# A change to a kernel

A Trainium2 kernel in Tile. Each change is traced through the code before it is run; then its result is given, and at the end why.

## The inputs

From the reference program:

~~~python
D_MODEL = 1024
BATCH = 1
SEQ = 1024
DEPTH = 1
ML_H = 4
ML_HD = D_MODEL // 8
ML_W = ML_H * ML_HD
ML_CONV = 4
ML_CHUNK = 64
ATT_H = 8
ATT_KV = 2
ATT_HD = 64
ATT_W = ATT_H * ATT_HD
WINDOW = 128
ATT_BLOCK = WINDOW
ROPE_THETA = 10000.0
MIX_W = ML_W + ATT_W
IN_COLS = 4 * ML_W + 2 * ML_H + ATT_W + 2 * ATT_KV * ATT_HD
D_FF = 2816
FFN_CONV = 3
N_MOD = 6
RMS_EPS = 1e-6
kernel_name = "hybrid_mlstm_swa_convffn_layer"
_drawn_inputs = setup_inputs
def setup_inputs(seed: int = 0) -> dict:
    key = jax.random.key(seed)
    ks = jax.random.split(key, 24)
    f32 = jnp.float32
    nrm = lambda k, shp, s: jax.random.normal(k, shp, f32) * s
    gain = lambda k, shp: 1.0 + 0.05 * jax.random.normal(k, shp, f32)
    L = DEPTH
    f_bias = jnp.linspace(3.0, 6.0, ML_H, dtype=f32)[None, :] + nrm(ks[7], (L, ML_H), 0.1)
    return {
        "x": nrm(ks[0], (BATCH, SEQ, D_MODEL), 1.0),
        "c": nrm(ks[1], (BATCH, D_MODEL), 1.0),
        "w_ada": nrm(ks[2], (L, D_MODEL, N_MOD * D_MODEL), 0.5 * D_MODEL ** -0.5),
        "b_ada": nrm(ks[3], (L, N_MOD * D_MODEL), 0.02),
        "pre_mix_g": gain(ks[4], (L, D_MODEL)),
        "w_in": nrm(ks[5], (L, D_MODEL, IN_COLS), D_MODEL ** -0.5),
        "ml_conv_w": nrm(ks[6], (L, ML_CONV, 2 * ML_W), ML_CONV ** -0.5),
        "ml_conv_b": nrm(ks[8], (L, 2 * ML_W), 0.02),
        "ml_i_b": nrm(ks[9], (L, ML_H), 0.1),
        "ml_f_b": f_bias,
        "ml_norm_g": gain(ks[10], (L, ML_H, ML_HD)),
        "attn_sinks": nrm(ks[11], (L, ATT_H), 1.0),
        "attn_norm_g": gain(ks[12], (L, ATT_W)),
        "w_out": nrm(ks[13], (L, MIX_W, D_MODEL), MIX_W ** -0.5),
        "post_mix_g": gain(ks[14], (L, D_MODEL)),
        "pre_ffn_g": gain(ks[15], (L, D_MODEL)),
        "w_up": nrm(ks[16], (L, D_MODEL, 2 * D_FF), D_MODEL ** -0.5),
        "ffn_conv_w": nrm(ks[17], (L, FFN_CONV, 2 * D_FF), FFN_CONV ** -0.5),
        "ffn_conv_b": nrm(ks[18], (L, 2 * D_FF), 0.02),
        "w_down": nrm(ks[19], (L, D_FF, D_MODEL), D_FF ** -0.5),
        "post_ffn_g": gain(ks[20], (L, D_MODEL)),
    }
def setup_inputs(seed=0):
    import zlib
    import numpy as np
    out = dict(_drawn_inputs(seed))
    spreads = {}
    factors = {'pre_mix_g': 3.941,
     'ml_conv_b': 64.0,
     'ml_i_b': 200.0,
     'ml_norm_g': 7.908,
     'attn_sinks': 22.9,
     'attn_norm_g': 4.366,
     'post_mix_g': 4.058,
     'pre_ffn_g': 2.942,
     'ffn_conv_b': 7.449,
     'post_ffn_g': 4.208}
    for name, (base, spread) in spreads.items():
        noise = np.random.default_rng([zlib.crc32(name.encode()), seed]).standard_normal(out[name].shape)
        drawn = base * np.exp(spread * noise) if base else spread * noise
        out[name] = __import__('jax').numpy.asarray(drawn.astype(out[name].dtype))
    for name, factor in factors.items():
        out[name] = (out[name] * factor).astype(out[name].dtype)
    return out
~~~

## The kernel

This version passes the check below. Parts that the changes do not touch are left out, as marked.

~~~python
import math
from contextlib import ExitStack
import numpy as np
import concourse.bass as bass
import concourse.tile as tile
from concourse import mybir
from concourse._compat import with_exitstack
F32 = mybir.dt.float32
F32R = mybir.dt.float32r
AF = mybir.ActivationFunctionType
ALU = mybir.AluOpType
AX = mybir.AxisListType
PSUM = bass.MemoryType.PSUM
DRAM = bass.MemoryType.DRAM
P = 128
D = 1024
S = 1024
NB = S // P
KD = D // P
# ... lines 20 to 24 left out
EPS = 1e-6
NEG = -1e30
C_BADA = 0
C_PREMIX = C_BADA + 48
C_PREFFN = C_PREMIX + 8
# ... lines 30 to 36 left out
NCOL = C_FCB + 2 * NFF
K_ID = 0
K_COS = K_ID + 128
K_SIN = K_COS + 256
NCONST = K_SIN + 256
VG = 264
VW = HD + 2
ATT0 = ML_H * VW
MIXC = ATT0 + 512
@with_exitstack
def layer_kernel(
# ... lines 48 to 56 stand in the diff
    w_up: bass.AP,
    w_down: bass.AP,
    cols: bass.AP,
    rows: bass.AP,
    consts: bass.AP,
    out: bass.AP,
    dbg=None,
):
    nc = tc.nc
    V, A, G, T = nc.vector, nc.scalar, nc.gpsimd, nc.tensor
    def f(ap):
        return ap.bitcast(F32)
    def bc(ap, axis, shape):
        return ap.unsqueeze(axis).to_broadcast(shape)
    def split(hi, lo, src, eng=V):
        return A.copy(hi, src), eng.tensor_tensor(lo, src, f(hi), op=ALU.subtract)
    def mm3(ps, lh, ll, rh, rl, first, last):
        T.matmul(ps, lh, rh, start=first, stop=False)
        T.matmul(ps, lh, rl, start=False, stop=False)
        return T.matmul(ps, ll, rh, start=False, stop=last)
    def rstd_of(dst, ssq, n):
        G.tensor_scalar(dst, ssq, 1.0 / n, EPS, op0=ALU.mult, op1=ALU.add)
        G.tensor_tensor(dst, dst, neghalf[:, : dst.shape[1]], op=ALU.pow)
    cp = ctx.enter_context(tc.tile_pool(name="const", bufs=1))
    drp = ctx.enter_context(tc.tile_pool(name="scratch", bufs=1, space=DRAM))
    ident = cp.tile([P, P], F32, name="ident")
    cv = cp.tile([P, NCOL], F32, name="cv")
    rw = cp.tile([P, 16], F32, name="rw")
    ones = cp.tile([P, P], F32, name="ones")
    neghalf = cp.tile([P, 8], F32, name="neghalf")
    mod = cp.tile([P, 48], F32, name="mod")
    gains = cp.tile([P, 4, 8], F32, name="gains")
    nsink = cp.tile([P, 8], F32, name="nsink")
    g_mix, g_ffn, p_mix, p_ffn = (gains[:, i, :] for i in range(4))
    g_dram = drp.tile([2, D], F32, name="g_dram")
    u_dram = drp.tile([2, 32, P], F32, name="u_dram")
    x1_dram = drp.tile([S, D], F32, name="x1_dram")
    hp = ctx.enter_context(tc.tile_pool(name="hT", bufs=1))
    mixp = ctx.enter_context(tc.tile_pool(name="mix", bufs=1))
    wp = ctx.enter_context(tc.tile_pool(name="w", bufs=1))
    px = ctx.enter_context(tc.tile_pool(name="psum_x", bufs=1, space=PSUM))
    adap = tc.alloc_tile_pool(name="ada", bufs=1, side="right")
    py = tc.alloc_tile_pool(name="psum_y", bufs=1, space=PSUM)
    mm = lambda name: px.tile([P, 512], F32, tag="mm", bufs=2, name=name)
    pB = lambda name: px.tile([P, 512], F32, tag="B", bufs=2, name=name)
    pA = lambda name: py.tile([P, 512], F32, tag="A", bufs=2, name=name)
    pC = lambda name: py.tile([P, 512], F32, tag="C", bufs=2, name=name)
    def block_tile(b, name):
        return mixp.tile([P, MIXC], F32, tag=f"mix{b}", name=name)
    def transposed_pair(i, name):
        return tuple(hp.tile([P, KD, 512], F32R, tag=f"{part}{i}", name=f"{name}{part}{i}") for part in ("hi", "lo"))
    def w_raw(name):
        return wp.tile([P, 4 * VG], F32, tag="raw", bufs=3, name=name)
    def w_pair(name):
        return tuple(wp.tile([P, 4 * VG], F32R, tag=part, bufs=3, name=f"{name}{part}") for part in ("hi", "lo"))
    rests = {}
    def w_unit(src, w, name, engs=(V,), dst=None):
        raw = w_raw(f"{name}raw")
        nc.sync.dma_start(raw[:, :w], src)
        hi, lo = (dst or w_pair)(name)
        n = w // len(engs)
        for i, eng in enumerate(engs):
            s = slice(i * n, (i + 1) * n)
            rests[name] = split(hi[:, s], lo[:, s], raw[:, s], eng)[1]
        return hi, lo
    cb = adap.tile([P, D], F32, name="cb")
    ubk = adap.tile([P, 4 + S], F32, name="ubk")
    yp = tc.alloc_tile_pool(name="first_qk", bufs=1, side="right")
# ... lines 125 to 133 stand in the diff
    def ada_sum(j, w):
        return V.scalar_tensor_tensor(w, w, 0.5, cb, op0=ALU.mult, op1=ALU.mult, accum_out=mod[:, j : j + 1])
    def behind(dma, mm_):
        tc.add_manual_dep(dma.ins, mm_.ins.name, mybir.DependencyInfo(mybir.DependencyClass.Sync, mybir.DependencyReason.DATA), reason="load in step")
    def order(later, earlier):
        tc.add_manual_dep(later.ins, earlier.ins.name, mybir.DependencyInfo(mybir.DependencyClass.NoSync, mybir.DependencyReason.DATA), reason="order")
    def mod_shift(part, k0, k1):
        s = slice(8 * part + k0, 8 * part + k1)
        V.tensor_tensor(mod[:, s], mod[:, s], cv[:, C_BADA + 8 * part + k0 : C_BADA + 8 * part + k1], op=ALU.add)
    def mod_gain(dst, part, base, k0, k1, plus):
        mod_shift(part, k0, k1)
        V.scalar_tensor_tensor(
            dst[:, k0:k1], mod[:, 8 * part + k0 : 8 * part + k1], plus,
            cv[:, base + k0 : base + k1], op0=ALU.add, op1=ALU.mult,
        )
    units = []
    NU = 22
    def ensure(n):
        while len(units) < min(n, NU):
            u = len(units)
            if u in (4, 5):
                units.append(w_unit(w_vg[u - 4], 4 * VG, f"w{u}"))
            else:
                units.append(w_unit(w_in[u if u < 4 else u - 2], 1024, f"w{u}"))
    front = tc.manual_schedule()
    front.__enter__()
    hT = [transposed_pair(i, "hT") for i in range(2)]
# ... lines 161 to 179 stand in the diff
            raw = w_raw(f"w{u}raw")
            units.append(w_pair(f"w{u}"))
            first.append((raw, *units[u]))
        c = slice(512 * i, 512 * (i + 1))
        nc.sync.dma_start(first[u][0][:, c], w_in[u][:, c])
    def first_split(u, i):
# ... lines 186 to 200 stand in the diff
    ada_pair(1)
    first_load(0, 1)
# ... lines 203 to 295 stand in the diff
        if k and k + 3 < KD:
# ... lines 297 to 305 stand in the diff
        next(sums, None)
        if k == 0:
            for u in range(2):
                for do in first_split(u, 1):
                    do()
        ensure({1: 3, 3: 4}.get(k, 0))
    ada_left = list(range(16, 48))
    def ada_bg(pool, after=None):
        j = ada_left.pop(0)
        did = ada_sum(j, ada_load(j, pool.tile([P, D], F32, tag="w", bufs=2, name=f"ada{j}")))
# ... lines 316 to 318 left out
    def token_group(u, n, evac):
        (h0, l0), (h1, l1) = units[u], units[u + 1]
        uh = [h0[:, : 4 * n].rearrange("p (k n) -> p k n", k=4), h1[:, : 4 * n].rearrange("p (k n) -> p k n", k=4)]
        ul = [l0[:, : 4 * n].rearrange("p (k n) -> p k n", k=4), l1[:, : 4 * n].rearrange("p (k n) -> p k n", k=4)]
        pairs = [(b, h) for p in (0, NB - 2) for h in range(2) for b in (p, p + 1)]
        todo = pairs[:4] + [(b, h) for b in range(2, NB - 2) for h in range(2)] + pairs[4:]
        tiles = {}
        for b, h in todo:
            hi, lo = hT[b // 4]
            ts = slice((b % 4) * P, (b % 4 + 1) * P)
            if b not in tiles:
                tiles[b] = mm(f"tg{u}_{b}")
            ps = tiles[b]
            for k in range(4 * h, 4 * h + 4):
                ends[u, b] = mm3(ps[:, :n], hi[:, k, ts], lo[:, k, ts], uh[h][:, k % 4, :], ul[h][:, k % 4, :], k == 0, k == KD - 1)
            if h:
                evac(b, ps)
    pkv = [p(f"kv{i}") for i in range(2) for p in (pA, pC)]
    pv = [p(f"v{i}") for i in range(2) for p in (mm, pB)]
    def passes(k):
        if k == 0:
            return [(n, b) for t in range(2) for n in range(2) for b in range(4 * t, 4 * t + 4)]
        return [(n, b) for n in ((0, 1) if k < KD - 1 else (1, 0)) for b in range(NB)]
    for k in range(KD):
        h_chunk(k)
        for n, b in passes(k):
                hi, lo = hT[b // 4]
                ts = slice((b % 4) * P, (b % 4 + 1) * P)
                uh, ul = (part[:, (k % 4) * 256 : (k % 4 + 1) * 256] for part in units[2 * (k // 4) + n])
                ps = (pkv, pv)[n][b // 2][:, 256 * (b % 2) : 256 * (b % 2 + 1)]
                mm3(ps, hi[:, k, ts], lo[:, k, ts], uh, ul, k == 0 and b % 2 == 0, k == KD - 1 and b % 2 == 1)
    V.tensor_scalar(nsink, rw[:, 8:16], -1.0, None, op0=ALU.mult)
    front.__exit__(None, None, None)
    ap0.release()
    mix = [block_tile(b, f"mix{b}") for b in range(NB)]
    vscale = 0.25 / math.sqrt(HD)
    def mix_v(b):
        return mix[b][:, :ATT0].rearrange("p (h v) -> p h v", h=ML_H)
    def mix_chunk(b, k):
        return mix_v(b)[:, k, :HD] if k < ML_H else mix[b][:, ATT0 + (k - ML_H) * P : ATT0 + (k - ML_H + 1) * P]
    ap_ = tc.alloc_tile_pool(name="att", bufs=1, side="right")
    khi = ap_.tile([P, S], F32R, name="khi")
    klo = ap_.tile([P, S], F32R, name="klo")
    vat = ap_.tile([P, NB, 2, 65], F32, name="vat")
    G.memset(vat[:, :, :, 64:65], 1.0)
    trig = ap_.tile([P, 2, NB, 32], F32, name="trig")
# ... lines 365 to 367 left out
    def rope(dst, src, b, nh):
        cb_ = cos[:, b, :].unsqueeze(1).unsqueeze(1).to_broadcast([P, nh, 2, 32])
        sb_ = sin[:, b, :].unsqueeze(1).to_broadcast([P, nh, 32])
        ta = ap_.tile([P, 256], F32, tag="ra", bufs=2, name=f"ra{b}_{nh}")
        tb = ap_.tile([P, 256], F32, tag="rb", bufs=2, name=f"rb{b}_{nh}")
        ta = ta[:, : nh * 64].rearrange("p (h t f) -> p h t f", h=nh, t=2)
        tb = tb[:, : nh * 64].rearrange("p (h t f) -> p h t f", h=nh, t=2)
        V.tensor_tensor(ta, src, cb_, op=ALU.mult)
        V.tensor_tensor(tb[:, :, 0, :], src[:, :, 1, :], sb_, op=ALU.mult)
        V.tensor_tensor(tb[:, :, 1, :], src[:, :, 0, :], sb_, op=ALU.mult)
        G.tensor_tensor(dst[:, :, 0, :], ta[:, :, 0, :], tb[:, :, 0, :], op=ALU.subtract)
        G.tensor_tensor(dst[:, :, 1, :], ta[:, :, 1, :], tb[:, :, 1, :], op=ALU.add)
    krs = {}
    def k_turn(b):
        ps = pkv[b // 2][:, 256 * (b % 2) : 256 * (b % 2 + 1)]
# ... lines 383 to 385 left out
        A.copy(vat[:, b, :, :64], ps[:, P : 2 * P].rearrange("p (v d) -> p v d", v=2))
    def k_split(b):
        pk = pB(f"pk{b}")
        T.transpose(pk[:, :P], krs[b][:, :P], ident)
        ts = slice(b * P, (b + 1) * P)
        split(khi[:, ts], klo[:, ts], pk[:, :P])
    later = ap_.tile([P, P], F32, name="later")
    G.memset(later, 1.0)
    G.affine_select(later, later, pattern=[[1, P]], compare_op=ALU.is_ge, fill=0.0, base=-1, channel_multiplier=-1)
    rsta = cp.tile([P, NB], F32, name="rsta")
    marks = []
    def att_front(gi, b, ps):
        qr = ap_.tile([P, 256], F32, tag="qr", bufs=2, name=f"qr{gi}_{b}")
        rope(qr.rearrange("p (h t f) -> p h t f", h=4, t=2),
             ps[:, :256].rearrange("p (h t f) -> p h t f", h=4, t=2), b, 4)
        pq = pB(f"pq{gi}_{b}")
        for i in range(2):
            T.transpose(pq[:, i * P : (i + 1) * P], qr[:, i * P : (i + 1) * P], ident)
        qhi = ap_.tile([P, 256], F32R, tag="qhi", bufs=2, name=f"qhi{gi}_{b}")
        qlo = ap_.tile([P, 256], F32R, tag="qlo", bufs=2, name=f"qlo{gi}_{b}")
        A.activation(qhi, pq[:, :256], AF.Copy, scale=0.125)
        marks.append(V.scalar_tensor_tensor(qlo, pq[:, :256], 0.125, f(qhi), op0=ALU.mult, op1=ALU.subtract))
        ngm = ap_.tile([P, 4], F32, tag="ngm", bufs=3, name=f"ngm{gi}_{b}")
        mx = ap_.tile([P, 4], F32, tag="mx", bufs=3, name=f"mx{gi}_{b}")
        es = ap_.tile([P, 4], F32, tag="es", bufs=4, name=f"es{gi}_{b}")
        sinks = rw[:, 8:16].rearrange("p (v j) -> p j v", v=2)[:, 2 * gi : 2 * gi + 2, :]
        nsk = nsink.rearrange("p (v j) -> p j v", v=2)[:, 2 * gi : 2 * gi + 2, :]
        sm = ap_.tile([P, 4, P], F32, tag="sm", bufs=4, name=f"sm{gi}_{b}")
        kn = P if b == 0 else 2 * P
        ks = slice((b + 1) * P - kn, (b + 1) * P)
        pss = [pA(f"s{gi}_{b}_{v}")[:, : 2 * kn].rearrange("p (j k) -> p j k", j=2) for v in range(2)]
        for i in range(2):
            for n, (qt, kt) in enumerate(((qhi, khi), (qhi, klo), (qlo, khi))):
                for v in range(2):
                    r = slice(64 * v, 64 * v + 64)
                    T.matmul(pss[v][:, i, :], qt[r, i * P : (i + 1) * P], kt[r, ks], start=n == 0, stop=n == 2)
        smv = sm.rearrange("p (j v) k -> p v j k", v=2)
        for v in range(2):
            si = smv[:, v]
            if b == 0:
                A.copy(si, pss[v])
                G.affine_select(si, si, pattern=[[0, 2], [-1, P]], compare_op=ALU.is_ge, fill=NEG, base=0, channel_multiplier=1)
            else:
                A.copy(si, pss[v][:, :, P:])
                V.copy_predicated(si, bc(later.bitcast(mybir.dt.uint32), 1, [P, 2, P]), pss[v][:, :, :P])
        V.tensor_reduce(mx, sm, axis=AX.X, op=ALU.max)
        V.scalar_tensor_tensor(ngm.rearrange("p (j v) -> p j v", v=2), mx.rearrange("p (j v) -> p j v", v=2), -1.0, nsk, op0=ALU.mult, op1=ALU.min)
        for i in range(4):
            A.activation(sm[:, i, :], sm[:, i, :], AF.Exp, bias=ngm[:, i : i + 1])
# ... lines 435 to 437 left out
    def att_back(gi, b, sm, den):
        pt = pB(f"pt{gi}_{b}").rearrange("p (a b) -> p a b", a=4)
        for i in range(4):
            T.transpose(pt[:, i, :], sm[:, i, :], ident)
        pT = ap_.tile([P, 4, P], F32, tag="pT", bufs=4, name=f"pT{gi}_{b}")
        A.copy(pT, pt)
        pTs = [(pT, vat[:, max(b - 1, 0)])]
        if b:
            pN = ap_.tile([P, 4, P], F32, tag="pT", bufs=4, name=f"pN{gi}_{b}")
            G.affine_select(pN, pT, pattern=[[0, 4], [1, P]], compare_op=ALU.is_ge, fill=0.0, base=0, channel_multiplier=-1)
            G.affine_select(pT, pT, pattern=[[0, 4], [-1, P]], compare_op=ALU.is_ge, fill=0.0, base=-1, channel_multiplier=1)
# ... lines 449 to 461 left out
        if gi == 1:
            sq = ap_.tile([P, 4, P], F32, tag="sm", bufs=4, name=f"asq{b}")
# ... lines 464 to 511 left out
    R = 32
# ... lines 513 to 520 left out
    V.tensor_scalar(tB, tA, 2.0, None, op0=ALU.add)
    V.reciprocal(tB, tB)
    V.tensor_tensor(tA, tA, tB, op=ALU.mult)
    V.tensor_tensor(tB, tA, tA, op=ALU.mult)
# ... lines 525 to 527 left out
    V.scalar_tensor_tensor(tC, tC, 1.0, tA, op0=ALU.add, op1=ALU.mult)
    V.tensor_scalar(tA, gf_, 0.0, None, op0=ALU.min)
    V.scalar_tensor_tensor(tC, tC, -2.0, tA, op0=ALU.mult, op1=ALU.add)
    def gates_rows():
# ... lines 532 to 543 left out
        V.tensor_tensor(arow, irow, brow, op=ALU.subtract)
        V.tensor_tensor_scan(crow, arow, arow, NEG, op0=ALU.max, op1=ALU.max)
        t1 = cut(736, R)
        t2 = cut(768, R)
# ... lines 548 to 564 left out
        A.activation(erow, urow, AF.Exp, bias=mprev)
        for i, r in enumerate((urow, erow)):
            nc.sync.dma_start(u_dram[i], r)
        V.tensor_tensor(brow, urow, brow, op=ALU.subtract)
# ... lines 569 to 571 left out
        A.activation(wrow, arow, AF.Exp, bias=urow[:, P - 1 : P])
# ... lines 573 to 588 left out
    lp = tc.alloc_tile_pool(name="ml", bufs=1, side="right")
    def conv_chunk(u, ch, name):
        hi, lo = units[u]
        hi = hi[:, :1024].rearrange("p (k n) -> p k n", k=8)
        lo = lo[:, :1024].rearrange("p (k n) -> p k n", k=8)
        kind, h = name[0], ch % 4
        if kind == "q":
            ub = wp.tile([P, 4 + S], F32, tag="ub", bufs=1, name=f"ub{name}")
# ... lines 597 to 610 left out
        A.activation(z, y, AF.Tanh, scale=0.5)
        V.scalar_tensor_tensor(y, z, 1.0, y, op0=ALU.add, op1=ALU.mult)
        return y
    def ml_head(h, q, k):
        ub = lp.tile([P, 2, NB, P], F32, tag="U", bufs=2, name=f"U{h}")
# ... lines 616 to 623 left out
        for g in range(2):
# ... lines 625 to 634 left out
            for i in range(4):
                bs = slice((4 * g + i) * P, (4 * g + i + 1) * P)
                T.matmul(pS[:, i * P : (i + 1) * P], k[:, bs], q[:, bs], start=True, stop=True)
                T.transpose(pK[:, i * P : (i + 1) * P], k[:, bs], ident)
            sq = lp.tile([P, 4, P], F32, tag="sq", bufs=2, name=f"sq{h}_{g}")
# ... lines 640 to 706 left out
    def row_broadcast(i, name, after=None):
        t = wp.tile([P, 4 + S], F32, tag="ub", name=name)[:, :D]
# ... lines 709 to 717 left out
    for k in range(KD):
        raw = w_raw(f"woraw{k}")
        nc.sync.dma_start(raw[:, :D], w_out[k * P : (k + 1) * P, :])
        wo.append([op.tile([P, D], F32R, name=f"wo{part}{k}") for part in ("hi", "lo")])
        split(*wo[k], raw[:, :D], G if k % 2 == 0 else V)
    o_group(u + 2, 1)
    py = tc.alloc_tile_pool(name="psum_z", bufs=1, space=PSUM)
    pU = lambda name: py.tile([P, D], F32, tag="u", bufs=2, name=name)
    halves = [slice(512 * h, 512 * (h + 1)) for h in range(2)]
    ssb = cp.tile([P, 2, NB], F32, name="ssb")
    rsb = cp.tile([P, 2, NB], F32, name="rsb")
# ... lines 729 to 731 left out
    F = [hp.tile([P, KD, 512], F32, tag=tag, name=f"F{i}") for i, tag in enumerate(("hi1", "lo1"))]
    def mix_t(b):
        mhi, mlo = (t[:, :D].rearrange("p (a b) -> p a b", a=KD) for t in w_pair(f"mt{b}"))
        for h in range(2):
            ps = pB(f"mtp{b}_{h}")
            for i in range(4):
                k = 4 * h + i
                T.transpose(ps[:, i * P : (i + 1) * P], mix_chunk(b, k), ident)
            for i in range(4):
                k = 4 * h + i
                gc = cv[:, C_MIXG + k : C_MIXG + k + 1]
                A.activation(mhi[:, k, :], ps[:, i * P : (i + 1) * P], AF.Copy, scale=gc)
                V.scalar_tensor_tensor(mlo[:, k, :], ps[:, i * P : (i + 1) * P], gc, f(mhi[:, k, :]), op0=ALU.mult, op1=ALU.subtract)
# ... lines 745 to 751 left out
    def w_slot(n, name):
        if n < 2 * EARLY:
            tag = ("hi", "lo")[n % 2]
        elif n < 2 * EARLY + 5:
            tag = "hi"
        else:
# ... lines 758 to 762 left out
            tag = "hi"
        return wp.tile([P, 4 * VG], F32R, tag=tag, bufs=3, name=name)[:, :D].rearrange("p (a b) -> p a b", a=2)
    def up_raw(j, v, when=0):
        if (j, v, when) not in raws:
            raws[j, v, when] = w_raw(f"fu{j}_{v}_{when}")[:, :D]
            nc.sync.dma_start(raws[j, v, when], w_up[2 * j + v])
        return raws[j, v, when]
    def up_tees(j):
        if j not in tees:
            g, v = up_raw(j, 0), up_raw(j, 1)
            t12, t34 = (mixp.tile([P, MIXC], F32, tag=f"mix{3 + i}", name=f"T{j}_{i}") for i in range(2))
            t = [t12[:, :512], t12[:, 512:D], t34[:, :512], t34[:, 512:D]]
            b11, b21, b12, b22 = g[:, :512], g[:, 512:], v[:, :512], v[:, 512:]
            V.tensor_tensor(t[0], b12, b11, op=ALU.subtract)
            V.tensor_tensor(t[1], b22, t[0], op=ALU.subtract)
            V.tensor_tensor(t[2], b22, b12, op=ALU.subtract)
            V.tensor_tensor(t[3], b21, t[1], op=ALU.subtract)
            tees[j] = t
        return tees[j]
    def fensure(n):
        for at in range(len(wq), min(n, len(flat))):
# ... lines 784 to 793 left out
            w = w_slot(at, f"w{j}_{i}")
            splits.append(split(w[:, 0], w[:, 1], src))
            wq[j, i] = w
    def half_tiles(tag, name):
        t = mixp.tile([P, MIXC], F32, tag=tag, name=name)
        return t[:, :512], t[:, 512:D]
    PAIR = (("mix1", "mix2"), ("mix5", "mix6"), ("mix3", "mix4"), ("mix1", "mix2"))
    def pair_sums(b):
        ts = slice(b * P, (b + 1) * P)
        f11, f12, f21, f22 = F[0][:, :4, ts], F[0][:, 4:, ts], F[1][:, :4, ts], F[1][:, 4:, ts]
        s1, s2, s3, s4 = (t.rearrange("p (a b) -> p a b", a=4) for i in PAIR[b] for t in half_tiles(i, f"s{i}_{b}"))
        V.tensor_tensor(s1, f21, f22, op=ALU.add)
        V.tensor_tensor(s2, s1, f11, op=ALU.subtract)
        V.tensor_tensor(s3, f11, f21, op=ALU.subtract)
        V.tensor_tensor(s4, f12, s2, op=ALU.subtract)
        return s1, s2, s3, s4
    def rstd(dst, ssq):
        V.tensor_scalar(dst, ssq, 1.0 / D, EPS, op0=ALU.mult, op1=ALU.add)
        G.tensor_tensor(dst, dst, neghalf[:, :1], op=ALU.pow)
    sums = []
    mts = [mix_t(0)]
    for b in range(NB):
        if b + 1 < NB:
            mts.append(mix_t(b + 1))
        mhi, mlo = mts[b]
        if b >= NB - 3:
            fensure(2 * (b - NB + 4))
        xb = w_raw(f"xr{b}")[:, :D]
        nc.sync.dma_start(xb, x[b * P : (b + 1) * P, :])
        y = pU(f"y{b}")
        for cs in halves:
            for k in range(KD):
                mm3(y[:, cs], mhi[:, k, :], mlo[:, k, :], wo[k][0][:, cs], wo[k][1][:, cs], k == 0, k == KD - 1)
        m = 0 if b == 6 else b
        t = block_tile(m, f"t{b}")[:, :D]
        A.activation(t, y, AF.Square, accum_out=ssb[:, 0, b : b + 1])
        rstd(rsb[:, 0, b : b + 1], ssb[:, 0, b : b + 1])
        t = block_tile(m, f"ty{b}")[:, :D]
        V.scalar_tensor_tensor(t, y, rsb[:, 0, b : b + 1], g1b, op0=ALU.mult, op1=ALU.mult)
        V.tensor_tensor(xb, xb, t, op=ALU.add)
        nc.scalar.dma_start(x1_dram[b * P : (b + 1) * P, :], xb)
        t = block_tile(m, f"tq{b}")[:, :D]
        A.activation(t, xb, AF.Square, accum_out=ssb[:, 1, b : b + 1])
        rstd(rsb[:, 1, b : b + 1], ssb[:, 1, b : b + 1])
        t = block_tile(m, f"tn{b}")[:, :D]
        V.tensor_scalar(t, xb, rsb[:, 1, b : b + 1], None, op0=ALU.mult)
        ts = slice((b % 4) * P, (b % 4 + 1) * P)
        for h in range(2):
            ps = mm(f"ht{b}_{h}")
            th = t[:, 512 * h : 512 * (h + 1)]
            for i in range(4):
                T.transpose(ps[:, i * P : (i + 1) * P], th[:, i * P : (i + 1) * P], ident)
            for i in range(4):
                k = 4 * h + i
                e, src = F[b // 4][:, k, ts], ps[:, i * P : (i + 1) * P]
                if h == 0:
                    V.tensor_scalar(e, src, g_ffn[:, k : k + 1], mod[:, 24 + k : 25 + k], op0=ALU.mult, op1=ALU.add)
                else:
                    A.activation(e, src, AF.Identity, bias=mod[:, 24 + k : 25 + k], scale=g_ffn[:, k : k + 1])
            if b < 4:
                a = (A11, A12)[h]
                split(a[:, 0, :, ts], a[:, 1, :, ts], F[0][:, 4 * h : 4 * h + 4, ts])
# ... lines 856 to 861 stand in the diff
        ts = slice(b * P, (b + 1) * P)
        for s, dst in zip(sums[b], (S1, S2, S3, S4)):
            cast, rest = split(dst[:, 0, :, ts], dst[:, 1, :, ts], s)
            if b == 0:
                order(cast, splits[2 * EARLY - 1][0])
                order(rest, splits[2 * EARLY - 1][1])
    left = {1: A11, 2: A12, 3: S4, 5: S1, 6: S2, 7: S3}
    hist = []
    def up_product(ps, j, i, first, last):
        fensure(flat.index((j, i)) + 6)
        w, a = wq[j, i], left[i]
        for k in range(4):
            ks = slice(k * P, (k + 1) * P)
            st, en = first and k == 0, last and k == 3
            T.matmul(ps, w[:, 0, ks], a[:, 0, k, :], start=st, stop=False, skip_group_check=True)
            T.matmul(ps, w[:, 0, ks], a[:, 1, k, :], start=False, stop=False, skip_group_check=True)
            ends = T.matmul(ps, w[:, 1, ks], a[:, 0, k, :], start=False, stop=en, skip_group_check=True)
        hist.append(ends)
    def conv3(src, ch, t):
        w = lambda i: cv[:, C_FCW + 3 * ch + i : C_FCW + 3 * ch + i + 1]
        A.activation(t, src, AF.Identity, bias=cv[:, C_FCB + ch : C_FCB + ch + 1], scale=w(2))
        for tap in (1, 0):
            sh = 2 - tap
            V.scalar_tensor_tensor(t[:, sh:], src[:, : S - sh], w(tap), t[:, sh:], op0=ALU.mult, op1=ALU.add)
    NP = 11
    a_dram = drp.tile([7, NP, P, 512], F32, name="a_dram")
    PLANE = {1: 0, 7: 1, 2: 2, 4: 3, 5: 4, 6: 5, 3: 6}
    aT = {}
    def ff_tile(tag, name):
        pool, kw = (wp, dict(bufs=1)) if tag == "ub" else (wp, dict(bufs=3)) if tag == "lo" else (mixp, {})
        n = {"ub": 4 + S, "lo": 4 * VG}.get(tag, MIXC)
        return pool.tile([P, n], F32, tag=tag, name=name, **kw)[:, :D]
    gate_c = {}
    def up_early(j):
        ps = pB(f"e{j}")
        ug = ff_tile(("mix0", "ub", "lo", "lo")[j], f"ug{j}")
        up_product(ps, j, 1, True, True)
        A.copy(ug[:, 512:], ps)
        up_product(ps, j, 2, False, True)
# ... lines 901 to 907 stand in the diff
            ug = gate_c[j]
            T.matmul(px_, ident, ug[:, 512:], start=True, stop=True, skip_group_check=True)
        else:
            ug = ff_tile("mix0", f"ug{j}")
            pz = pB(f"Z{j}")
            up_product(px_, j, 1, True, True)
            A.copy(p1, px_)
            up_product(pz, j, 2, True, True)
            V.tensor_tensor(ug[:, :512], p1, pz, op=ALU.add)
        up_product(px_, j, 6, False, True)
        u2 = p1
        A.copy(u2, px_)
        up_product(py_, j, 5, True, True)
        A.copy(p5, py_)
        up_product(px_, j, 7, False, True)
        V.tensor_tensor(uv[:, 512:], p5, px_, op=ALU.add)
        up_product(py_, j, 3, False, True)
        V.tensor_tensor(uv[:, :512], u2, py_, op=ALU.add)
        up_product(px_, j, 4, False, True)
        A.copy(ug[:, 512:], px_)
        yv = ff_tile("mix5", f"yv{j}")
        yg = ff_tile("mix7" if j % 2 else ("mix6", "ub")[j // 2 % 2], f"yg{j}")
        conv3(uv, NFF + j, yv)
        conv3(ug, j, yg)
        A.activation(yg, yg, AF.Gelu_apprx_tanh)
        V.tensor_tensor(yg, yg, yv, op=ALU.mult)
        aT[j] = yg
        if j % 2:
# ... lines 936 to 938 left out
            tags = ("lo", "ub") if j == 1 else ("lo", "lo") if j < NFF - 1 else ("mix3", "mix4")
            s12, s4 = ff_tile(tags[0], f"s12_{r}"), ff_tile(tags[1], f"s4_{r}")[:, :512]
            V.tensor_tensor(s12[:, :512], a21, a22, op=ALU.add)
            V.tensor_tensor(a21, a11, a21, op=ALU.subtract)
            V.tensor_tensor(s12[:, 512:], s12[:, :512], a11, op=ALU.subtract)
            V.tensor_tensor(s4, a12, s12[:, 512:], op=ALU.subtract)
# ... lines 945 to 951 left out
    sums.append(pair_sums(3))
# ... lines 953 to 958 left out
    sp.release()
    dp = tc.alloc_tile_pool(name="down", bufs=1, side="right")
    STREAM = AHEAD = 5
    rb = {}
    HOME = {5: "hi0", 6: "hi0", 7: "lo0", 8: "lo0", 0: "hi1", 1: "hi1"}
    def resident(r):
        if r not in rb:
            if r in HOME:
                mates = [q for q in HOME if HOME[q] == HOME[r]]
                t = hp.tile([P, 2, 4, 512], F32, tag=HOME[r], name=f"rb{r}")
                rb.update({q: t[:, n] for n, q in enumerate(mates)})
            else:
                rb[r] = dp.tile([P, 4, 512], F32, name=f"rb{r}")
        return rb[r]
# ... lines 973 to 979 stand in the diff
        i = n % 10
        if i >= 6:
            return wslots["l"][:, i - 6]
        return wp.tile([P, 4 * VG], F32R, tag=("hi", "lo")[i % 2], bufs=3, name=name)[:, :D].rearrange("p (a b) -> p a b", a=2)
    def d_source(i, r):
        if i == 1:
            a = aT[NFF - 2][:, :512]
            if r < STREAM or r < NP - 1:
                t = w_raw(f"ra{i}_{r}")[:, :D]
# ... lines 989 to 992 left out
            return a, w
        if (i, r) not in araw:
            t = w_raw(f"ra{i}_{r}")[:, :D].rearrange("p (a c) -> p a c", a=2)
            n = min(2, NP - r)
            nc.sync.dma_start(t[:, :n], a_dram[PLANE[i], r : r + n].rearrange("a p c -> p a c"))
            for m in range(n):
                araw[i, r + m] = t[:, m]
        q = resident(r)
        if i == 2:
# ... lines 1002 to 1017 stand in the diff
            a, w = d_source(i, r)
            pair = []
            for part, src in (("A", a), ("B", w)):
                t = d_slot(f"{part}{i}_{r}")
                split(t[:, 0], t[:, 1], src)
                pair.append(t)
            uq[i, r] = pair
    def d_unit(ps, i, r, first, last, tbs):
        a, w = uq[i, r]
        for tb in tbs:
            ts = slice(tb * P, (tb + 1) * P)
            T.matmul(ps[tb], a[:, 0, ts], w[:, 0], start=first and r == 0, stop=False, skip_group_check=True)
            T.matmul(ps[tb], a[:, 0, ts], w[:, 1], start=False, stop=False, skip_group_check=True)
            ends = T.matmul(ps[tb], a[:, 1, ts], w[:, 0], start=False, stop=last and r == NP - 1, skip_group_check=True)
        hist.append(ends)
    def d_product(ps, i, first, n=NP):
        for r in range(n):
# ... lines 1035 to 1042 stand in the diff
    for tb in range(4):
        A.copy(sn[tb], X[tb])
    Z = d_banks("dz")
    d_product(Z, 2, True)
    y0 = [dp.tile([P, D], F32, name=f"y0_{tb}") for tb in range(4)]
    c22 = [dp.tile([P, 512], F32, name=f"c22_{tb}") for tb in range(4)]
# ... lines 1049 to 1061 stand in the diff
    for tb in range(4):
        V.tensor_tensor(c22[tb], s5[tb], X[tb], op=ALU.add)
        A.activation(s5[tb], c22[tb], AF.Square, accum_out=ssb[:, 1, 4 + tb : 5 + tb])
        V.tensor_scalar(ssb[:, 1, 4 + tb : 5 + tb], ssb[:, 1, 4 + tb : 5 + tb], D * EPS, None, op0=ALU.add)
        V.tensor_tensor(c22[tb], c22[tb], g2b[:, 512:], op=ALU.mult)
        x1s.append(ff_tile(f"mix{4 + tb}", f"x1_{tb}"))
        behind(nc.sync.dma_start(x1s[tb], x1_dram[tb * P : (tb + 1) * P, :]), hist[-1])
# ... lines 1069 to 1074 stand in the diff
        densure(units.index((4, r)) + 1)
    for tb in range(4):
        junk = ff_tile("mix0", f"junk{tb}")
        rs = rsb[:, 0, tb : tb + 1]
        A.activation(junk, y0[tb], AF.Square, accum_out=ssb[:, 0, tb : tb + 1])
        rstd_of(rs, ssb[:, 0, tb : tb + 1], D)
        V.tensor_tensor(y0[tb], y0[tb], g2b, op=ALU.mult)
        V.scalar_tensor_tensor(y0[tb], y0[tb], rs, x1s[tb], op0=ALU.mult, op1=ALU.add)
        nc.sync.dma_start(out[tb * P : (tb + 1) * P, :], y0[tb])
    x1s = []
# ... lines 1085 to 1095 stand in the diff
        V.tensor_scalar(rs, s2[:, 0:1], s2[:, 1:2], 1.0 / D, op0=ALU.add, op1=ALU.mult)
        G.tensor_tensor(rs, rs, neghalf[:, :1], op=ALU.pow)
        for h, src in enumerate((yg, c22[tb])):
# ... lines 1099 to 1105 stand in the diff
    half = 32
    inv = (10000.0 ** (-np.arange(half) / half)).astype(np.float32)
    ang = np.arange(S, dtype=np.float32)[:, None] * inv[None, :]
    for base, fn in ((K_COS, np.cos), (K_SIN, np.sin)):
        t = fn(ang.astype(np.float64)).astype(np.float32).reshape(NB, P, half)
        k[:, base : base + NB * half] = t.transpose(1, 0, 2).reshape(P, NB * half)
    return k
def _columns(v):
    return v.reshape(-1, P).T
def _layout(inputs):
    g = {n: np.asarray(a) for n, a in inputs.items()}
    w_in = g["w_in"][0]
    qk, vm, om, gt, qa, ka, va = np.split(w_in, [1024, 1536, 2048, 2056, 2568, 2696], axis=1)
    heads = [0, 4, 1, 5, 2, 6, 3, 7]
    qa = np.concatenate([qa[:, 64 * h : 64 * h + 64] for h in heads], axis=1)
    half_units = lambda w: w.reshape(2, 4, P, w.shape[1]).transpose(0, 2, 1, 3).reshape(2, P, -1)
    chunk_unit = lambda w: w.reshape(1, KD, P, w.shape[1]).transpose(0, 2, 1, 3).reshape(1, P, -1)
    w_vg = half_units(np.concatenate([vm[:, :256], gt], axis=1))
    pair = [half_units(np.concatenate([ka, va], axis=1)), half_units(vm[:, 256:])]
    parts = [w[i : i + 1] for i in range(2) for w in pair]
    parts += [half_units(qa[:, :256]), half_units(qa[:, 256:])]
    for h in range(ML_H):
        parts.append(chunk_unit(qk[:, 128 * h : 128 * h + 128]))
        parts.append(chunk_unit(qk[:, 512 + 128 * h : 512 + 128 * h + 128]))
    for p in range(2):
        parts.append(half_units(om[:, 256 * p : 256 * p + 256]))
    w_up = g["w_up"][0].reshape(KD, P, 2, NFF, P).transpose(3, 2, 1, 0, 4).reshape(2 * NFF, P, D)
    cv = np.concatenate(
        [
            _columns(g["b_ada"][0]),
            _columns(g["pre_mix_g"][0]),
            _columns(g["pre_ffn_g"][0]),
            _columns(g["post_mix_g"][0]),
            _columns(g["post_ffn_g"][0]),
            _columns(g["ml_norm_g"][0].reshape(-1)),
            _columns(g["attn_norm_g"][0]),
            g["ml_conv_w"][0].reshape(4, 8, P).transpose(2, 1, 0).reshape(P, 32),
            _columns(g["ml_conv_b"][0]),
            g["ffn_conv_w"][0].reshape(3, 2 * NFF, P).transpose(2, 1, 0).reshape(P, 6 * NFF),
            _columns(g["ffn_conv_b"][0]),
# ... lines 1146 to 1161 stand in the diff
        "w_up": w_up,
        "w_down": g["w_down"][0],
        "cols": cv,
        "rows": rows,
        "consts": _constants(),
    }
def kernel(**inputs):
    import concourse.bacc as _bacc
    from concourse.bass_utils import run_bass_kernel_spmd as _run
    nc = _bacc.Bacc("TRN2", target_bir_lowering=False, num_devices=1)
    arrays, args = {}, []
    for name, a in _layout(inputs).items():
        a = np.ascontiguousarray(a)
        arrays[f"in_{name}_dram"] = a
        args.append(nc.dram_tensor(f"in_{name}_dram", a.shape, mybir.dt.from_np(a.dtype), kind="ExternalInput").ap())
    args.append(nc.dram_tensor("out_dram", (S, D), F32, kind="ExternalOutput").ap())
# ... lines 1178 to 1180 left out
    return r.results[0]["out_dram"].reshape(1, S, D)
~~~

## The check

Each version is built for the chip and then run in the instruction-level simulator with its race detector on. The run must end, and the outputs must be finite and agree with the reference within bounds. A version can fail by a data race, a semaphore race, a deadlock, NaN or inf, wrong values, a read of memory that it has not written, or a refusal by the build. The simulator fills memory that was never written with NaN and refuses most reads of bytes that still belong to an earlier tile. Tile gives a tile its slot at its first write; tiles of one tag take their slots in the order in which the code first writes them, while other ready work may be reordered; a deadlock over slots is found when the kernel is built.

## Change 1, to the kernel above

~~~diff
--- before.py
+++ after.py
@@ -48,9 +48,9 @@
     ctx: ExitStack,
     tc: tile.TileContext,
     x: bass.AP,
+    xt: bass.AP,
     w_ada: bass.AP,
     c: bass.AP,
-    ccol: bass.AP,
     w_vg: bass.AP,
     w_in: bass.AP,
     w_out: bass.AP,
@@ -125,9 +125,10 @@
     ap0 = tc.alloc_tile_pool(name="start", bufs=1, side="right")
     xT = ap0.tile([P, KD, S], F32, name="xT")
     ch8, th8 = (ap0.tile([KD, P], F32, name=n) for n in ("ch8", "th8"))
-    cc8, tc8 = (ap0.tile([P, KD], F32, name=n) for n in ("cc8", "tc8"))
+    eps = ap0.tile([P, 1], F32, name="eps")
     V.memset(ones, 1.0)
     V.memset(neghalf, -0.5)
+    V.memset(eps, EPS)
     def ada_load(j, w):
         nc.sync.dma_start(w, w_ada[j * P : (j + 1) * P, :])
         return w
@@ -161,19 +162,20 @@
     ssq = cp.tile([P, NB], F32, name="ssq")
     rst = cp.tile([P, NB], F32, name="rst")
     gb = cp.tile([P, KD], F32, name="gb")
-    xs = [block_tile(b, f"x{b}")[:, :D] for b in range(NB)]
-    def x_load(b):
-        nc.sync.dma_start(xs[b], x[b * P : (b + 1) * P, :])
-    def ada_tile(i, j):
-        i = i if i < 10 else (i - 10) ^ 1
-        if i < 2:
+    sqs = [block_tile(i, f"sq{i}")[:, :D] for i in range(2)]
+    acc = block_tile(2, "acc")[:, :D]
+    rbc = block_tile(3, "rbc")[:, :D]
+    def x_load(k):
+        nc.sync.dma_start(xT[:, k, :], xt[k * P : (k + 1) * P, :])
+    def ada_tile(k, i, j):
+        if k % 4 == 0:
             return ap0.tile([P, D], F32, tag=f"w{i}", name=f"ada{j}")
-        return block_tile(i - 2, f"ada{j}")[:, :D]
+        return block_tile((4, 6, 0)[k % 4 - 1] + i, f"ada{j}")[:, :D]
     adas = {}
     def ada_pair(k, which=(0, 1)):
         for i in which:
             j = (8 + k, k)[i]
-            adas[j] = ada_load(j, ada_tile(2 * k + i, j))
+            adas[j] = ada_load(j, ada_tile(k, i, j))
     first = []
     def first_load(u, i):
         if len(first) <= u:
@@ -186,15 +188,12 @@
         raw, hi, lo = (t[:, 512 * i : 512 * (i + 1)] for t in first[u])
         return lambda: A.copy(hi, raw), lambda: V.tensor_tensor(lo, raw, f(hi), op=ALU.subtract)
     nc.scalar.dma_start(ch8, c.rearrange("o (k m) -> (o k) m", k=KD))
-    nc.scalar.dma_start(cc8, ccol)
     x_load(0)
     nc.sync.dma_start(ident, consts[:, K_ID : K_ID + P])
-    for b in range(1, 6):
-        x_load(b)
+    for k in range(1, KD):
+        x_load(k)
+    ada_pair(0, (0,))
     nc.sync.dma_start(cv, cols)
-    ada_pair(0, (0,))
-    x_load(6)
-    x_load(7)
     ada_pair(0, (1,))
     first_load(0, 0)
     first_load(1, 0)
@@ -203,93 +202,82 @@
     first_load(1, 1)
     ada_pair(2)
     nc.sync.dma_start(rw, rows.to_broadcast([P, 16]))
-    ada_pair(3)
-    def x_square(b):
-        A.activation(hT[1][1][:, 6:8, :], xs[b].rearrange("p (a b) -> p a b", a=2), AF.Square, accum_out=ssq[:, b : b + 1])
-        rstd_of(rst[:, b : b + 1], ssq[:, b : b + 1], D)
-    xps = {}
-    def x_turn(b):
-        V.tensor_scalar(xs[b], xs[b], rst[:, b : b + 1], None, op0=ALU.mult)
-        for h in range(2):
-            ps = xps[b, h] = (mm, pB)[h](f"xtp{b}")
-            for i in range(4):
-                T.transpose(ps[:, i * P : (i + 1) * P], xs[b][:, (4 * h + i) * P : (4 * h + i + 1) * P], ident)
-    def x_evac(b, h, copy):
-        copy(xT[:, 4 * h : 4 * h + 4, b * P : (b + 1) * P], xps[b, h].rearrange("p (a b) -> p a b", a=4))
     def shift_gain(k):
         c = slice(k, k + 1)
         V.tensor_tensor(mod[:, c], mod[:, c], cv[:, C_BADA + k : C_BADA + k + 1], op=ALU.add)
         V.scalar_tensor_tensor(g_mix[:, c], mod[:, 8 + k : 9 + k], cv[:, C_PREMIX + k : C_PREMIX + k + 1], gb[:, c], op0=ALU.mult, op1=ALU.add)
+    halves_ = [slice(512 * t, 512 * (t + 1)) for t in range(2)]
+    def h_scale(k, ts, r):
+        V.scalar_tensor_tensor(xT[:, k, ts], xT[:, k, ts], g_mix[:, k : k + 1], r, op0=ALU.mult, op1=ALU.mult)
     def h_part(k, t):
-        c = slice(k, k + 1)
-        hk = xT[:, k, 512 * t : 512 * (t + 1)]
+        hk = xT[:, k, halves_[t]]
         hi, lo = (part[:, k, :] for part in hT[t])
+        sh = mod[:, k : k + 1]
         return (
-            lambda: A.activation(hk, hk, AF.Identity, bias=mod[:, c], scale=g_mix[:, c]),
-            lambda: V.tensor_scalar(hk, hk, g_mix[:, c], mod[:, c], op0=ALU.mult, op1=ALU.add),
-            lambda: A.copy(hi, hk),
-            lambda: V.tensor_tensor(lo, hk, f(hi), op=ALU.subtract),
+            lambda: A.activation(hi, hk, AF.Identity, bias=sh),
+            lambda: V.scalar_tensor_tensor(lo, hk, sh, f(hi), op0=ALU.add, op1=ALU.subtract),
         )
-    C_, D_ = A.copy, V.tensor_copy
-    x_square(0)
+    def x_square(k, ts):
+        A.activation((acc if k == 0 else sqs[k % 2])[:, ts], xT[:, k, ts], AF.Square)
+    def x_add(k, ts):
+        V.tensor_tensor(acc[:, ts], acc[:, ts], sqs[k % 2][:, ts], op=ALU.add)
+    whole = slice(0, S)
+    x_square(0, whole)
     A.activation(th8, ch8, AF.Tanh, scale=0.5)
     V.scalar_tensor_tensor(ch8, th8, 1.0, ch8, op0=ALU.add, op1=ALU.mult)
-    A.activation(tc8, cc8, AF.Tanh, scale=0.5)
-    V.scalar_tensor_tensor(cc8, tc8, 1.0, cc8, op0=ALU.add, op1=ALU.mult)
-    V.tensor_scalar(cc8, cc8, 0.5, None, op0=ALU.mult)
-    x_turn(0)
-    x_square(1)
-    x_turn(1)
-    x_square(2)
-    x_evac(0, 1, D_)
-    mps = []
-    def ada_product(j):
-        if not mps:
-            mps.append(pA("mod0"))
-        for k in range(KD):
-            T.matmul(mps[0][:, j : j + 1], adas[j][:, k * P : (k + 1) * P], cc8[:, k : k + 1], start=k == 0, stop=k == KD - 1)
-    for b in range(2, NB):
-        x_turn(b)
-        if b + 1 < NB:
-            x_square(b + 1)
-        x_evac(b - 2, 0, C_)
-        x_evac(b - 1, 1, D_ if b < 6 else C_)
-        if b == 4:
-            V.scalar_tensor_tensor(gb, cv[:, C_BADA + 8 : C_BADA + 16], 1.0, cv[:, C_PREMIX : C_PREMIX + 8], op0=ALU.add, op1=ALU.mult)
-        if b == 4:
-            ada_product(8)
-        if b == 5:
-            ada_product(0)
-    x_evac(6, 0, C_)
     cbs = []
     for h in range(2):
-        cbs.append(pA(f"cb{h}"))
+        cbs.append((mm, pB)[h](f"cb{h}"))
         for i in range(4):
             k = 4 * h + i
             T.matmul(cbs[h][:, i * P : (i + 1) * P], ident[:KD, k : k + 1].to_broadcast([KD, P]), ch8, start=True, stop=True)
-    V.tensor_tensor(mod[:, 0:1], mps[0][:, 0:1], cv[:, C_BADA : C_BADA + 1], op=ALU.add)
-    V.scalar_tensor_tensor(g_mix[:, 0:1], mps[0][:, 8:9], cv[:, C_PREMIX : C_PREMIX + 1], gb[:, 0:1], op0=ALU.mult, op1=ALU.add)
-    h0, h1 = h_part(0, 0), h_part(0, 1)
-    w0, w1 = first_split(0, 0), first_split(1, 0)
-    h0[1]()
-    w0[0]()
-    h0[2]()
-    w0[1]()
-    h0[3]()
-    x_evac(7, 0, D_)
-    w1[0]()
-    w1[1]()
-    h1[1]()
-    h1[2]()
-    h1[3]()
-    x_evac(7, 1, C_)
+    x_square(1, whole)
+    x_add(1, whole)
+    x_square(2, whole)
+    x_add(2, whole)
     for h in range(2):
         A.copy(cb[:, 512 * h : 512 * (h + 1)], cbs[h])
+    for k in range(3, KD - 1):
+        x_square(k, whole)
+        x_add(k, whole)
+    k = KD - 1
+    pss = pA("ss")
+    for t in range(2):
+        x_square(k, halves_[t])
+    for t in range(2):
+        x_add(k, halves_[t])
+        for b in range(4 * t, 4 * t + 4):
+            T.matmul(pss[:, b : b + 1], acc[:, b * P : (b + 1) * P], ones[:, 0:1], start=True, stop=True)
+    ada_pair(3)
+    for t in range(2):
+        bs = slice(4 * t, 4 * t + 4)
+        A.activation(rst[:, bs], pss[:, bs], AF.Identity, bias=eps, scale=1.0 / D)
+        G.tensor_tensor(rst[:, bs], rst[:, bs], neghalf[:, bs], op=ALU.pow)
+    rbs = [p("rb") for p in (mm, pB)]
+    for b in range(NB):
+        T.matmul(rbs[b // 4][:, b % 4 * P : (b % 4 + 1) * P], rst[:, b : b + 1].to_broadcast([P, P]), ident, start=True, stop=True)
+    V.scalar_tensor_tensor(gb, cv[:, C_BADA + 8 : C_BADA + 16], 1.0, cv[:, C_PREMIX : C_PREMIX + 8], op0=ALU.add, op1=ALU.mult)
     def ada_sums(k):
         for j in (8 + k, k):
             ada_sum(j, adas[j])
             yield
         shift_gain(k)
+    for _ in ada_sums(0):
+        pass
+    w0, w1 = first_split(0, 0), first_split(1, 0)
+    w0[0]()
+    h0, h1 = h_part(0, 0), h_part(0, 1)
+    h_scale(0, halves_[0], rbs[0])
+    h0[0]()
+    w0[1]()
+    h0[1]()
+    A.copy(rbc[:, :512], rbs[0])
+    w1[0]()
+    w1[1]()
+    h_scale(0, halves_[1], rbs[1])
+    h1[0]()
+    h1[1]()
+    A.copy(rbc[:, 512:], rbs[1])
     for _ in ada_sums(1):
         pass
     def h_chunk(k):
@@ -297,9 +285,9 @@
             ada_pair(k + 3)
         sums = ada_sums(k + 2) if k + 2 < KD else iter(())
         if k + 1 < KD:
+            h_scale(k + 1, whole, rbc)
             for t in range(2):
-                act, _, cast, rest = h_part(k + 1, t)
-                act()
+                cast, rest = h_part(k + 1, t)
                 cast()
                 next(sums, None)
                 rest()
@@ -856,6 +844,9 @@
         if 4 <= b < 7:
             sums.append(pair_sums(b - 4))
     op.release()
+    py.release()
+    pd = tc.alloc_tile_pool(name="psum_d", bufs=1, space=PSUM)
+    pD = lambda name: pd.tile([P, 512], F32, tag="d", bufs=4, name=name)
     sp = tc.alloc_tile_pool(name="sums", bufs=1, side="right")
     S1, S2, S3, S4 = (pair_tile(sp, f"S{i}", f"S{i}") for i in (1, 2, 3, 4))
     def pair_split(b):
@@ -901,7 +892,7 @@
         A.copy(ug[:, :512], ps)
         gate_c[j] = ug
     def up(j):
-        px_, py_ = mm(f"X{j}"), pU(f"Y{j}")[:, :512]
+        px_, py_ = mm(f"X{j}"), pD(f"Y{j}")
         uv = ff_tile("mix1", f"uv{j}")
         p1, p5 = half_tiles("mix2", f"q{j}")
         if j < EARLY:
@@ -973,7 +964,7 @@
     def w_quarter(dst, r, q):
         c = 2 * r + q // 2
         behind(nc.sync.dma_start(dst, w_down[c * P : (c + 1) * P, halves[q % 2]]), hist[-9 if len(uq) < 2 else -6 if len(uq) < AHEAD else -1])
-    units = [(i, r) for i in (1, 2, 5, 6, 7, 3, 4) for r in range(NP)]
+    units = [(i, r) for i in (1, 2, 6, 5, 7, 3, 4) for r in range(NP)]
     uq, araw = {}, {}
     def d_slot(name):
         n = len(uq) * 2 + (name[0] == "B")
@@ -1002,16 +993,23 @@
             if r < STREAM:
                 w_quarter(q[:, 0], r, 0)
             w_quarter(q[:, 2], r, 2)
-        elif i == 5:
             w_quarter(q[:, 1], r, 1)
             V.tensor_tensor(q[:, 0], q[:, 1], q[:, 0], op=ALU.subtract)
         elif i == 6:
             w_quarter(q[:, 3], r, 3)
-            V.tensor_tensor(q[:, 0], q[:, 3], q[:, 0], op=ALU.subtract)
+            if r % 2 == 0:
+                t2s[:] = half_tiles(f"mix{5 + r // 2 % 2}", f"t2_{r}")
+            t2 = t2s[r % 2]
+            V.tensor_tensor(t2, q[:, 3], q[:, 0], op=ALU.subtract)
+            return araw[i, r], t2
+        elif i == 5:
             V.tensor_tensor(q[:, 1], q[:, 3], q[:, 1], op=ALU.subtract)
+        elif i == 7:
+            V.tensor_tensor(q[:, 2], q[:, 2], q[:, 3], op=ALU.subtract)
         elif i == 3:
-            V.tensor_tensor(q[:, 2], q[:, 2], q[:, 0], op=ALU.subtract)
-        return araw[i, r], q[:, {1: 0, 2: 2, 5: 0, 6: 0, 7: 1, 3: 3, 4: 2}[i]]
+            V.tensor_tensor(q[:, 2], q[:, 2], q[:, 0], op=ALU.add)
+        return araw[i, r], q[:, {1: 0, 2: 2, 5: 0, 7: 1, 3: 3, 4: 2}[i]]
+    t2s = []
     def densure(n):
         for at in range(len(uq), min(n, len(units))):
             i, r = units[at]
@@ -1035,8 +1033,9 @@
             densure(units.index((i, r)) + AHEAD)
             d_unit(ps, i, r, first, True, range(4))
     def d_banks(name):
-        u = pU(f"{name}u")
-        return [mm(f"{name}0"), pB(f"{name}1"), u[:, :512], u[:, 512:]]
+        return [mm(f"{name}0"), pB(f"{name}1")] + [pD(f"{name}{i}") for i in (2, 3)]
+    in_order = tc.manual_schedule(engines={mybir.EngineType.DVE})
+    in_order.__enter__()
     X = d_banks("dx")
     d_product(X, 1, True)
     sn = [t for i in (0, 1) for t in half_tiles(f"mix{i}", f"p1_{i}")]
@@ -1049,13 +1048,13 @@
     for tb in range(4):
         V.tensor_tensor(y0[tb][:, :512], sn[tb], Z[tb], op=ALU.add)
     Y = Z
+    d_product(X, 6, False)
+    for tb in range(4):
+        A.copy(sn[tb], X[tb])
     d_product(Y, 5, True)
     s5 = [t for i in (2, 3) for t in half_tiles(f"mix{i}", f"p5_{i}")]
     for tb in range(4):
         A.copy(s5[tb], Y[tb])
-    d_product(X, 6, False)
-    for tb in range(4):
-        A.copy(sn[tb], X[tb])
     d_product(X, 7, False)
     g2b = row_broadcast(1, "g2b", hist[-40])
     x1s = []
@@ -1069,6 +1068,7 @@
     d_product(Y, 3, False)
     for tb in range(4):
         V.tensor_tensor(y0[tb][:, 512:], sn[tb], Y[tb], op=ALU.add)
+    in_order.__exit__(None, None, None)
     TAIL = 4
     d_product(X, 4, False, NP - TAIL)
     for r in range(NP - TAIL, NP):
@@ -1085,11 +1085,14 @@
     for tb in range(4):
         x1s.append(ff_tile(f"mix{4 + tb}", f"x1_{4 + tb}"))
         nc.sync.dma_start(x1s[tb], x1_dram[(4 + tb) * P : (5 + tb) * P, :])
-    for n, tb in enumerate((2, 0, 1, 3)):
+    last = tc.manual_schedule(engines={mybir.EngineType.PE})
+    with last:
+        for tb in range(4):
+            for r in range(NP - TAIL, NP):
+                d_unit(X, 4, r, False, True, [tb])
+    for tb in range(4):
         b = 4 + tb
-        for r in range(NP - TAIL, NP):
-            d_unit(X, 4, r, False, True, [tb])
-        yg, junk = half_tiles(f"mix{n}", f"fin{tb}")
+        yg, junk = half_tiles(f"mix{tb}", f"fin{tb}")
         s2, rs = ssb[:, :, b], rsb[:, 0, b : b + 1]
         A.activation(junk, X[tb], AF.Square, accum_out=ssb[:, 0, b : b + 1])
         V.tensor_tensor(yg, X[tb], g2b[:, :512], op=ALU.mult)
@@ -1099,7 +1102,7 @@
             V.scalar_tensor_tensor(src, src, rs, x1s[tb][:, halves[h]], op0=ALU.mult, op1=ALU.add)
             (nc.sync, nc.scalar)[h].dma_start(out[b * P : (b + 1) * P, halves[h]], src)
     dp.release()
-    py.release()
+    pd.release()
 def _constants():
     k = np.zeros((P, NCONST), np.float32)
     k[:, K_ID : K_ID + P] = np.eye(P, dtype=np.float32)
@@ -1146,16 +1149,12 @@
         ],
         axis=1,
     )
-    w_ada = np.ascontiguousarray(g["w_ada"][0].T)
-    for j in (0, 8):
-        b = slice(j * P, (j + 1) * P)
-        w_ada[b] = g["w_ada"][0][:, b].reshape(KD, P, P).transpose(1, 0, 2).reshape(P, D)
     rows = np.concatenate([g["ml_i_b"][0], g["ml_f_b"][0], g["attn_sinks"][0]])[None, :]
     return {
         "x": g["x"].reshape(S, D),
-        "w_ada": w_ada,
+        "xt": g["x"].reshape(S, D).T,
+        "w_ada": g["w_ada"][0].T,
         "c": g["c"].reshape(1, D),
-        "ccol": _columns(g["c"]),
         "w_vg": w_vg,
         "w_in": np.concatenate(parts, axis=0),
         "w_out": g["w_out"][0],
~~~

### Trace

1. Hunks in order.
 - Signature: `xt` added after `x`, `ccol` dropped.
 - `ap0`: `cc8`/`tc8` removed, `eps` [P,1] added and memset.
 - Front: `sqs` in tags mix0/1, `acc` in mix2, `rbc` in mix3; `x_load` fills `xT` directly; `ada_tile` gets a new map.
 - Norm: squares on ScalarE, adds on VectorE, matmuls into `pA("ss")`, `rb` tiles in tags mm and B; `h_part` has two steps.
 - After `op.release()`: `py` released, `pd` opened with tag "d", bufs 4.
 - `up`: `py_` comes from `pD`.
 - Down: product order 1,2,6,5,7,3,4; `d_source` rewritten; `t2` in mix5/6; `d_banks` on `pD`; a fixed DVE order.
 - Tail: a PE-ordered block, then finishing per tb.
 - Layout: `xt` added, plain `w_ada` transpose.

2. Arguments. The signature reads x, xt, w_ada, c, w_vg; the dict gives "x", "xt", "w_ada", "c", "w_vg". `args` follows dict order, so they match. `xt` is (1024, 1024) = x.T, made contiguous before the run; row k*128+p goes to `xT[p, k, :]`. `w_ada` rows j*128..j*128+127 are plain columns of the weight, as `ada_sum` needs now that j=0 and j=8 also go through it.

3. Norm arithmetic. Is `acc` complete before the matmul? k=0 writes `acc`; k=1 writes `sqs[1]`, then `x_add(1)`; k=2 uses `sqs[0]`; k=7 uses `sqs[1]` in halves. The square for k=3 rewrites `sqs[1]` after the add for k=1 reads it, a tracked WAR. `T.matmul(pss[:, b:b+1], acc[:, b*P...], ones[:, 0:1])` gives the token sum over p: [128,128]^T by [128,1]. Eight starts share one bank, yet each is a complete group; per the Trainium skill's PSUM page a first matmul clears bits, not data, so earlier columns survive. `A.activation(..., bias=eps, scale=1.0/D)` gives ss/D+eps and pow −0.5 gives rstd. GpSimd touches only `rst` and `neghalf`, both SBUF.

4. Broadcast. lhsT = `rst[:, b:b+1]` broadcast over 128 columns, rhs = ident: out[m,n] = rst[n,b]. The column layout in `rbs[b//4]` is 4×128 = 512, one bank. `h_scale` has one PSUM input, `r`, and SBUF others, which is legal. `A.copy(rbc[:, :512], rbs[0])` and its partner cover 1024 columns before `h_scale(1, whole, rbc)` in `h_chunk(0)`.

5. h. hi = round(xT+shift), lo = (xT+shift)−hi, with xT already scaled by g_mix and r. Is `g_mix` ready? `ada_sums(0)` is exhausted before `h_scale(0)`, `ada_sums(1)` before `h_chunk(0)`; in `h_chunk(k)` three `next` calls (two in the t loop, one after) run both sums and `shift_gain(k+2)`. `gb` precedes `ada_sums(0)`, and `cb` is copied before k=3. The chain is complete, also at k=5, which finishes 7.

6. Ada slots. Pair 0: w0/w1; 1: mix4/5; 2: mix6/7; 3: mix0/1; 4: w0/w1; 5: mix4/5; 6: mix6/7; 7: mix0/1. Pair 3 has the tags of `sqs`. Could its load block something needed by the squares? It is issued after `x_add(7)`; every x load, cv and first load is earlier on the sync queue, and the squares end without it. Pair k+3 replaces pair k−1, already summed. No cycle. mix2 and mix3 have no ada user.

7. PSUM in the front. mm: cb0, rb, v0, v1 with 2 slots; B the same. v0 needs cb released (copied to `cb`), v1 needs rb released (copied to `rbc`), all before `h_chunk(0)` and its matmuls in the manual order. A: ss, kv0, kv1; kv1 reuses ss after its ScalarE reads. Both halves of ss are written before either read in code, so bank dependencies order them.

8. Leftover names. `ssq` is allocated and no longer touched in printed lines; whether an omitted line reads it cannot be seen. `xs`, `cc8` and `x_turn` have no printed later use.

9. PSUM pools. px has mm 2 + B 2 = 4 banks; `psum_z` had 2 tiles of 4096 B = 4 banks; `pd` has 4×2 KiB = 4 banks. The sum stays 8. The y loop's last `pU` reader precedes `py.release()` in code. Printed code after it has no `pU`: `up` and `d_banks` both use `pD`. Lines 945-951 and 953-958 are omitted and not guessed at.

10. Winograd algebra, q0..q3 = B11, B12, B21, B22. i=2: q1 loaded, q0 = B12−B11 = T1, returns B21. For r<5, q0 is loaded just there; for r≥5 it presumably came in the i=1 load (omitted lines 989-992; the passing i=2 branch skips it too). i=6: q3 = B22, t2 = B22−T1 = T2. i=5: q1 = B22−B12 = T3, returns q0 = T1. i=7: q2 = B21−B22, returns T3. i=3: q2 = B21−B22+T1 = B21−T2, returns B22. i=4: q2. All agree with the old values. Each overwritten quarter had its split emitted earlier, a tracked WAR.

11. Accumulators. X: P1, saved to sn; y0 left = sn+Z = P1+P2; X+=P6, sn=U2; Y starts P5, s5=P5; X+=P7; c22 = s5+X; Y+=P3; y0 right = sn+Y = U2+P5+P3; X+=P4. Moving P6 before P5 puts the new `sn` copy after the VectorE read of the old sn; it is still the U2 wanted.

12. r=0,1 mix5; 2,3 mix6; 4,5 mix5; 6,7 mix6; 8,9 mix5; 10 mix6. `t2s` is filled at r=0 by slice assignment, and defined before any `densure` call. mix6 holds `aT[20]` (20//2%2 = 0), whose i=1 readers come earlier. Later x1 tiles in mix4..7 follow the last t2.

13. Fixed DVE order: can it deadlock? `densure(index+5)` makes units up to index+4 before `d_unit(index)`; unit index+4 takes the slot of index−1, whose matmuls are earlier. The add y0=sn+Z sits behind splits of product 6 r=0..4; those need matmuls of product 2 only. c22 waits for product 7, whose splits are all emitted earlier. t2_4 waits for splits of r=0,1, also earlier. Raw slots (3) carry pairs consumed in order. Every wait points backwards.

14. Tail. The four tb groups run in PE order; the splits for r=7..10 come from the loop before (8 slots of 10). `half_tiles(f"mix{tb}")` takes mix0..3 after junk, sn and s5 readers; no later printed reader of those remains.

15. Weighing. No certain fault was found. The riskiest new access is the fixed DVE order beside slot reuse, closed by `densure(units.index((i, r)) + AHEAD)`; next is `pd` over the old banks, closed by `py.release()` standing after the last `pU` use printed. The residual risk is the build's slot handling and unseen lines. A pass is forecast.

Verdict before the run: it passes the check (chance of passing: 77 in 100).

### Result

The version passed the check.

## Why change 1 passed

A near version deadlocked:

~~~text
DeadlockException: Deadlock detected!
Tile ubq1_3072 (needed by I-3073, InstMemset from kernel.py::587) is waiting for a slot of tag 'ub' of pool 'w' (bufs=1); all of that tag's slots are held by ubq0_2785.
Tile mix2_718 (needed by I-762, InstMemset from kernel.py::474) is waiting for a slot of tag 'mix2' (without tag= or offset=, a tile's tag is its name) of pool 'mix' (bufs=1); all of that tag's slots are held by acc_115.
Tile sq1_114 (needed by I-168, InstActivation from kernel.py::222) is waiting for a slot of tag 'mix1' of pool 'mix' (bufs=1); all of that tag's slots are held by ada3_153.
[cut]
~~~

From that version to this one:

~~~diff
--- before.py
+++ after.py
@@ -203,5 +203,4 @@
     ada_pair(2)
     nc.sync.dma_start(rw, rows.to_broadcast([P, 16]))
-    ada_pair(3)
     def shift_gain(k):
         c = slice(k, k + 1)
@@ -250,4 +249,5 @@
         for b in range(4 * t, 4 * t + 4):
             T.matmul(pss[:, b : b + 1], acc[:, b * P : (b + 1) * P], ones[:, 0:1], start=True, stop=True)
+    ada_pair(3)
     for t in range(2):
         bs = slice(4 * t, 4 * t + 4)
~~~

The riskiest place is tags mix0 and mix1, shared by `sqs` and ada pair 3. `ada_tile(3, i, j)` computes `(4, 6, 0)[2] + i`, so `ada11` goes to mix0 and `ada3` to mix1. The deciding rule, given in the check's text and confirmed by the message, is that a tile takes its slot at its first write, not where `sqs` is made.

The passing version calls `ada_pair(3)` after the last `x_add`. Both square tiles are therefore written first, and the loads need only those adds to finish.

In the near version `ada_pair(3)` stood after the `rw` load, ahead of every square. Its DMA took mix1 first, as the message says: `sq1_114`, needed by an `InstActivation`, waits for a slot "held by ada3_153". That activation is `x_square(1)`, the first write of `sqs[1]`.

`ada3` is released only after `ada_sum(3)`, reached in `h_chunk(1)`. Within `manual_schedule` that sum comes after `x_add(1)`, which reads `sqs[1]`. It also needs `cb`, copied by ScalarE after `x_square(1)`. The cycle closes. The wait for mix2, held by `acc_115`, follows from it, since `acc` still has adds to come; the wait for `ub` is likely a consequence too.

On a chip. No chip run of this version is shown, and a pass in the simulator leaves that open.

The trace in hindsight. Step 6 decided it: it asked whether pair 3's load could block the squares, and closed that with its issue after `x_add(7)`.

Step 13 is false in "behind splits of product 6 r=0..4". At product 2's last unit, index 21, `densure(26)` makes units up to 25, which is product 6 r=0..3. Their slots belonged to units 17..20, so its conclusion stands.

Step 14's "come from the loop before" is false if it means the `densure` loop over `range(NP - TAIL, NP)`. `d_product` at r=6, index 72, already calls `densure(77)`, making all 77 units.

Step 10 is false in "Each overwritten quarter had its split emitted earlier": `q[:, 1]` is overwritten at i=5 and is split only at i=7. Its earlier reader is the subtraction at i=2, which precedes the overwrite in code, so the values stand. Step 10 also guessed at left-out lines ("presumably"); steps 8 and 9 left unseen lines open. The pass settles these and the fixed DVE order, in the simulator only.

To carry over. When loads are moved or retagged onto scratch tiles' single-buffer tags, compare the order of first writes. If the load writes first and its release depends on work using the scratch tile, the build deadlocks.
